# A change to a kernel

A Trainium2 kernel in Tile. Each change is traced through the code before it is run; then its result is given, and at the end why.

## The inputs

From the reference program:

~~~python
D_MODEL = 2048
BATCH = 1
SEQ = 256
DEPTH = 2
GRID_W = 64
MIX_WIDTH = D_MODEL
HALF = MIX_WIDTH // 2
HEAD_DIM = 128
NA_HEADS = HALF // HEAD_DIM
NA_WIN_ROWS_MAX = 8
NA_WIN_COLS = 16
HG_HEADS = HALF // HEAD_DIM
HG_EXPAND = 128
HG_FDIM = HG_HEADS * HG_EXPAND
HG_VDIM = HALF // HG_HEADS
HG_CHUNK = 64
POOL_WINDOWS = (2, 4, 8, 16)
POOL_GROUPS = len(POOL_WINDOWS)
POOL_GROUP_DIM = HALF // POOL_GROUPS
GQA_Q_HEADS = HALF // HEAD_DIM
GQA_KV_HEADS = 2
KV_W = GQA_KV_HEADS * HEAD_DIM
Q_BLOCK = 128
ROPE_THETA = 10000.0
FFN_HIDDEN = -(-8 * D_MODEL // (3 * 256)) * 256
AB_IN = 3 * HALF + 2 * HG_FDIM + HG_FDIM + 2 * HALF
CD_IN = HALF + HALF + 2 * KV_W
N_AB = (DEPTH + 1) // 2
N_CD = DEPTH // 2
DN_ALPHA = (2 * DEPTH) ** 0.25
DN_BETA = (8 * DEPTH) ** -0.25
LN_EPS = 1e-5
RMS_EPS = 1e-6
kernel_name = "hybrid_natten_hgrn2_pool_gqa_encoder"
_drawn_inputs = setup_inputs
def setup_inputs(seed: int = 0) -> dict:
    key = jax.random.key(seed)
    ks = jax.random.split(key, 19)
    n = jax.random.normal
    f32 = jnp.float32
    return {
        "x": n(ks[0], (BATCH, SEQ, D_MODEL), f32),
        "ab_w_in": n(ks[1], (N_AB, D_MODEL, AB_IN), f32) * D_MODEL ** -0.5,
        "ab_w_out": n(ks[2], (N_AB, MIX_WIDTH, D_MODEL), f32) * (MIX_WIDTH ** -0.5 * DN_BETA),
        "na_rpb": 0.1 * n(ks[3], (N_AB, NA_HEADS, 2 * NA_WIN_ROWS_MAX - 1, 2 * NA_WIN_COLS - 1), f32),
        "hg_lb_logits": 0.5 * n(ks[4], (N_AB, HG_FDIM), f32),
        "hg_norm_w": 1.0 + 0.1 * n(ks[5], (N_AB, HALF), f32),
        "cd_w_in": n(ks[6], (N_CD, D_MODEL, CD_IN), f32) * D_MODEL ** -0.5,
        "cd_w_out": n(ks[7], (N_CD, MIX_WIDTH, D_MODEL), f32) * (MIX_WIDTH ** -0.5 * DN_BETA),
        "pool_w": n(ks[8], (N_CD, POOL_GROUPS, POOL_GROUP_DIM, POOL_GROUP_DIM), f32) * POOL_GROUP_DIM ** -0.5,
        "pool_scale": 1.0 + 0.1 * n(ks[9], (N_CD, HALF), f32),
        "d_q_norm": 1.0 + 0.1 * n(ks[10], (N_CD, HEAD_DIM), f32),
        "d_k_norm": 1.0 + 0.1 * n(ks[11], (N_CD, HEAD_DIM), f32),
        "ln_mix_g": 1.0 + 0.1 * n(ks[12], (DEPTH, D_MODEL), f32),
        "ln_mix_b": 0.02 * n(ks[13], (DEPTH, D_MODEL), f32),
        "ffn_w_gate": n(ks[14], (DEPTH, D_MODEL, FFN_HIDDEN), f32) * D_MODEL ** -0.5,
        "ffn_w_up": n(ks[15], (DEPTH, D_MODEL, FFN_HIDDEN), f32) * D_MODEL ** -0.5,
        "ffn_w_down": n(ks[16], (DEPTH, FFN_HIDDEN, D_MODEL), f32) * (FFN_HIDDEN ** -0.5 * DN_BETA),
        "ln_ffn_g": 1.0 + 0.1 * n(ks[17], (DEPTH, D_MODEL), f32),
        "ln_ffn_b": 0.02 * n(ks[18], (DEPTH, D_MODEL), f32),
    }
def setup_inputs(seed=0):
    import zlib
    import numpy as np
    out = dict(_drawn_inputs(seed))
    spreads = {}
    factors = {'na_rpb': 8.0, 'hg_norm_w': 3.546, 'd_q_norm': 8.0, 'd_k_norm': 8.0, 'pool_scale': 2.727}
    for name, (base, spread) in spreads.items():
        noise = np.random.default_rng([zlib.crc32(name.encode()), seed]).standard_normal(out[name].shape)
        drawn = base * np.exp(spread * noise) if base else spread * noise
        out[name] = __import__('jax').numpy.asarray(drawn.astype(out[name].dtype))
    for name, factor in factors.items():
        out[name] = (out[name] * factor).astype(out[name].dtype)
    return out
~~~

## The kernel

This version passes the check below. Parts that the changes do not touch are left out, as marked.

~~~python
import math
from contextlib import ExitStack
import numpy as np
import concourse.bass as bass
import concourse.tile as tile
from concourse import mybir
from concourse._compat import with_exitstack
from concourse.masks import make_identity
F32 = mybir.dt.float32
F32R = mybir.dt.float32r
I32 = mybir.dt.int32
AF = mybir.ActivationFunctionType
ALU = mybir.AluOpType
PSUM = bass.MemoryType.PSUM
P = 128
T = 256
NT = T // P
D = 2048
KT = D // P
NCH = 512
HEADS = 8
HID = 5632
NHC = HID // NCH
GRID_W = 64
NA_COLS = 16
POOL_WINDOWS = (2, 4, 8, 16)
EDGE = max(POOL_WINDOWS) // 2
LEVELS = (1, 2, 4, 8, 16, 32, 64)
ALPHA = 4.0 ** 0.25
LN_EPS = 1e-5
RMS_EPS = 1e-6
QSCALE = 128 ** -0.5
FILL = -3.0e38
A_Q, A_K, A_V, H_Q, H_FF, H_FB, H_I, H_G = (8 * i for i in range(8))
def ab_plan():
    def chunk(kind, i):
        if kind in ("g", "v"):
            return [(H_G if kind == "g" else A_V) + 4 * i + a for a in range(4)]
        first, second = {"hgz": (H_FF, H_FB), "hgq": (H_Q, H_I), "qk": (A_Q, A_K)}[kind]
        return [first + 2 * i, first + 2 * i + 1, second + 2 * i, second + 2 * i + 1]
    return [((kind, i), chunk(kind, i)) for kind, i in AB_ORDER]
def cd_plan():
    return [
        ("kv", list(range(16, 20))),
        (("q", 0), list(range(8, 12))),
        (("q", 1), list(range(12, 16))),
        (("c", 0), list(range(0, 4))),
        (("c", 1), list(range(4, 8))),
    ]
AB_ORDER = (('hgz', 0), ('hgq', 0), ('hgz', 1), ('hgq', 1), ('g', 0), ('v', 0), ('qk', 0), ('qk', 1), ('hgz', 2), ('hgq', 2), ('hgz', 3), ('hgq', 3), ('v', 1), ('qk', 2), ('qk', 3), ('g', 1))
AB_OUT_GROUPS = (2, 0, 1, 3)
CD_OUT_GROUPS = (2, 0, 3, 1)
FIRST_STEP = 5
HELD = 6
FREE = 7
ROUNDS = (((2, 3), (0, 1)), ((4, 5), (2, 3)), ((6, 7), (4, 5)), ((8, 9), (6, 7)), ((10,), (8,)))
LAST = (9, 10)
SEVEN = (4, 5, 6, 7)
PLAIN = (0, 1, 2, 3)
GAPS = (2, 1, 1, 2)
@with_exitstack
def trunk(ctx: ExitStack, tc: tile.TileContext, a, out):
    nc = tc.nc
    mult, add, sub = ALU.mult, ALU.add, ALU.subtract
    cp = ctx.enter_context(tc.tile_pool(name="cp", bufs=1))
    wp = ctx.enter_context(tc.tile_pool(name="wp", bufs=1))
    ap_ = ctx.enter_context(tc.tile_pool(name="acts", bufs=1))
    sm = ctx.enter_context(tc.tile_pool(name="sm", bufs=4))
    banks = {}
    def open_banks(kind):
        if banks:
            banks["stack"].close()
        stack = ctx.enter_context(ExitStack())
        pool = stack.enter_context(tc.tile_pool(name="ps", bufs=1, space=PSUM, reuse_waits="tile"))
        banks.update(stack=stack, pool=pool, kind=kind)
    def bank(tag, bufs):
        return banks["pool"].tile([P, NCH], F32, tag=tag, name=tag, bufs=bufs)
    open_banks("uses")
    mhalf = cp.tile([P, 32], F32, name="mhalf")[:, :8]
    nc.gpsimd.memset(mhalf, -0.5)
    ident = cp.tile([P, P], F32, name="ident")
    make_identity(nc, ident)
    def acc():
        return bank("acc", 3 if banks["kind"] == "uses" else 4)
    def trp():
        return bank("tr", 2) if banks["kind"] == "uses" else bank("un", 4)
    def mxp():
        return bank("mx", 3)
    def transpose(o, src, eye):
        return nc.tensor.transpose(o, src, eye)
    def split(hi, lo, src):
        nc.scalar.copy(hi, src)
        return nc.vector.tensor_tensor(lo, src, hi.bitcast(F32), op=sub).ins
    pending = []
    rings = [(wp, 4)]
    turn = [0]
    def open_ring(pool, bufs):
        rings.append((pool, bufs))
        turn[0] = -12
    ahead = []
    held = [0]
    last_load = [None]
    low = []
    first = [True]
    idle_work = []
    def load_half(src, between=()):
        behind = ahead if held[0] > 0 else ()
        held[0] -= 1
        slots = [r for r in rings for _ in range(r[1])]
        pool, bufs = rings[0] if turn[0] < 0 else slots[turn[0] * 3 % len(slots) if len(slots) % 3 else turn[0] % len(slots)]
        turn[0] += 1
        with tc.high_priority(offset=400):
            raw = wp.tile([P, 2, NCH], F32, tag="raw", name="raw", bufs=4)
            hi = pool.tile([P, 2, NCH], F32R, tag="whi", name="whi", bufs=bufs)
            lo = pool.tile([P, 2, NCH], F32R, tag="wlo", name="wlo", bufs=bufs)
            parts = 1 + len(between)
            n = 2 // parts
            for i in range(parts):
# ... lines 119 to 125 left out
                with ExitStack() as order:
                    for ins in behind:
                        order.enter_context(tc.issue_after(ins))
                    low.append(split(hi[:, s, :], lo[:, s, :], raw[:, s, :]))
        return hi, lo
    def two(k):
        return k, k + 1
    later = []
    def half_done(n=1):
        for entry in list(later):
            entry[0] -= n
            if entry[0] <= 0:
                later.remove(entry)
                entry[1]()
    def mm_chunk(halves, lhs, outs, tok_major=False, after=None, before=None, seeded=False):
        n = len(halves)
        loaded = []
        def step():
            if next(pending[0], None) is None:
                pending.pop()
        def mms(i, tok, pin=False, kks=(0, 1)):
            hi, lo = loaded[i]
            for kk in kks:
                xh, xl = lhs(tok, halves[i][1][kk])
                to = halves[i][2] if len(halves[i]) > 2 else 0
                same = [j for j in range(n) if len(halves[j]) < 3 or halves[j][2] == to]
                first = i == same[0] and kk == 0
                last = i == same[-1] and kk == 1
                o = outs[tok][to] if len(halves[i]) > 2 else outs[tok]
                mm3(o, (xh, xl), (hi[:, kk, :], lo[:, kk, :]), first and not seeded, last, pin, skip_group_check=seeded)
        if tok_major:
            for i, half in enumerate(halves):
                src = half[0]
                if pending and i >= FREE:
                    held[0] = 1
                loaded.append(load_half(src))
            for tok in range(NT):
                for i in range(n):
                    if pending and i >= FIRST_STEP:
                        step()
                    mms(i, tok, True)
                    if pending and tok == 0:
                        held[0] = HELD
                while pending:
                    step()
                if after:
                    after(tok)
        else:
            for i, half in enumerate(halves):
                src = half[0]
                loaded.append(load_half(src, before(i) if before else ()))
                if i >= n // 2:
                    with tc.issue_after(low[-1]):
                        for work in idle_work[:2]:
                            work()
                    del idle_work[:2]
                for kks in ((0,), (1,)) if before and i == 0 else ((0, 1),):
                    for tok in range(NT):
                        mms(i, tok, kks=kks)
                half_done()
            if after:
                for tok in range(NT):
                    after(tok)
    def rstd_of(var, n, scale=None, eps=LN_EPS):
        r = sm.tile([P, 8], F32, tag="rstd", name="rstd", bufs=6)
        if scale is None:
            nc.vector.tensor_scalar(r[:, :n], var, eps, None, op0=add)
        else:
            nc.vector.tensor_scalar(r[:, :n], var, scale, eps, op0=mult, op1=add)
        nc.gpsimd.tensor_tensor(r[:, :n], r[:, :n], mhalf[:, :n], op=ALU.pow)
        return r
    def new_xT():
        xh = [ap_.tile([P, KT, P], F32R, tag=f"xTh{t}", name=f"xTh{t}") for t in range(NT)]
        xl = [ap_.tile([P, KT, P], F32R, tag=f"xTl{t}", name=f"xTl{t}") for t in range(NT)]
        return xh, xl
    def new_yT():
        yh = ap_.tile([P, 4, T], F32R, tag="yTh", name="yTh", bufs=4)
        yl = ap_.tile([P, 4, T], F32R, tag="yTl", name="yTl", bufs=4)
        return yh, yl
    def x_lhs(xT):
        return lambda tok, k: (xT[0][tok][:, k, :], xT[1][tok][:, k, :])
    def y_lhs(groups):
        def f(tok, k):
            g = groups[k // 4]
            s = slice(tok * P, (tok + 1) * P)
            return g[0][:, k % 4, s], g[1][:, k % 4, s]
        return f
    def transpose4(src, hi, lo, ahead_by=0):
        t = trp()
        for k in range(4):
            transpose(t[:, k * P : (k + 1) * P], src[:, k * P : (k + 1) * P], ident)
        v = t.rearrange("p (k t) -> p k t", k=4)
        with tc.high_priority(offset=ahead_by):
            return split(hi, lo, v)
    def split_tile(pool, shape, src, tag, bufs=1):
        hi = pool.tile(shape, F32R, tag=tag + "h", name=tag + "h", bufs=bufs)
        lo = pool.tile(shape, F32R, tag=tag + "l", name=tag + "l", bufs=bufs)
        if src is not None:
            split(hi, lo, src)
        return hi, lo
    def mm3(o, lhs, rhs, start, stop, pin=False, **more):
        for n, (a, b) in enumerate(((1, 0), (0, 0), (0, 1))):
            ins = nc.tensor.matmul(o, lhs[a], rhs[b], start=start and n == 0, stop=stop and n == 2, **more)
            if pin:
                tc.keep_in_program_order(ins)
    def at(pair, *ix):
        return pair[0][ix], pair[1][ix]
    def new_stats():
        return [sm.tile([P, 4, 6], F32, tag=f"st{t}", name=f"st{t}", bufs=1) for t in range(NT)]
    def residual_tools(res, gam, bet, betT, stats, defer=False):
        def seed(tok, n, psum, scale):
            with tc.high_priority(offset=400):
                nc.scalar.activation(psum, res[tok][:, n * NCH : (n + 1) * NCH], AF.Copy, scale=scale)
        def evac(tok, n, psum, keep=False):
            nc.vector.bn_stats(stats[tok][:, n, :], psum)
            if not keep:
                nc.scalar.copy(res[tok][:, n * NCH : (n + 1) * NCH], psum)
        def norm(tok, xT=None, out_rows=None, late={}):
            mv = sm.tile([P, 2], F32, tag="mv", name="mv", bufs=2)
            nc.vector.bn_aggr(mv, stats[tok])
            rstd = rstd_of(mv[:, 1:2], 1)
            def cols(j):
                s = slice(j * NCH, (j + 1) * NCH)
                return res[tok][:, s], gam[:, s], bet[:, s]
            def centre(j):
                r, g, _ = cols(j)
                return nc.vector.scalar_tensor_tensor(r, late.get(j, r), mv[:, 0:1], g, op0=sub, op1=mult)
            def scale(j):
                r, _, b = cols(j)
                return nc.vector.scalar_tensor_tensor(r, r, rstd[:, 0:1], b, op0=mult, op1=add)
            def store(j):
                nc.sync.dma_start(out_rows[tok * P : (tok + 1) * P, j * NCH : (j + 1) * NCH], cols(j)[0])
            if out_rows is None:
                for j in range(4):
                    dve = centre(j)
                for j in range(4):
                    r = cols(j)[0]
                    act = nc.scalar.activation(r, r, AF.Copy, scale=rstd[:, 0:1])
                ahead[:] = [dve.ins, act.ins]
                pending.append(flip(tok, xT))
            else:
                for j in (3, 0, 1):
                    tc.keep_in_program_order(centre(j))
                r, _, b = cols(3)
                nc.scalar.activation(r, r, AF.Copy, scale=rstd[:, 0:1])
                nc.gpsimd.tensor_tensor(r, r, b, op=add)
                for j in (0, 1, 2):
                    if j == 2:
                        tc.keep_in_program_order(centre(j))
                    tc.keep_in_program_order(scale(j))
                    store(j)
                store(3)
        def flip(tok, xT):
            for j in range(4):
                s = slice(j * NCH, (j + 1) * NCH)
                r = res[tok][:, s]
                with tc.high_priority(offset=1000):
                    t = mxp() if j % 2 else trp()
                    for k in range(4):
                        tc.keep_in_program_order(transpose(t[:, k * P : (k + 1) * P], r[:, k * P : (k + 1) * P], ident))
                    for part in range(2):
                        for k in range(4):
                            hi, lo = xT[0][tok][:, 4 * j + k, :], xT[1][tok][:, 4 * j + k, :]
                            tk, bk = t[:, k * P : (k + 1) * P], betT[:, 4 * j + k : 4 * j + k + 1]
                            if part == 0:
                                act = nc.scalar.activation(hi, tk, AF.Identity, bias=bk)
                            else:
                                dve = nc.vector.scalar_tensor_tensor(lo, tk, bk, hi.bitcast(F32), op0=add, op1=sub)
                if defer:
                    idle_work.append(lambda r=r, s=s: nc.vector.tensor_tensor(r, r, bet[:, s], op=add))
                else:
                    nc.gpsimd.tensor_tensor(r, r, bet[:, s], op=add)
                if j == 3:
                    ahead[:] = [dve.ins, act.ins]
                yield j
        return seed, evac, norm
    def load_gb(pool, i, which):
        g = pool.tile([P, D], F32, tag="gam", name="gam", bufs=1)
        b = pool.tile([P, D], F32, tag="bet", name="bet", bufs=1)
        nc.sync.dma_start(g, a[f"ln_{which}_g"][i : i + 1, :].to_broadcast([P, D]))
        nc.sync.dma_start(b, a[f"ln_{which}_b"][i : i + 1, :].to_broadcast([P, D]))
        bT = pool.tile([P, 64], F32, tag="betT", name="betT", bufs=1)[:, :KT]
        nc.sync.dma_start(bT, a[f"ln_{which}_bT"][i])
        return g, b, bT
    def out_proj(w, order, groups, res, gb):
        seed, evac, norm = residual_tools(res, *gb, new_stats(), True)
        lhs = y_lhs(groups)
        xT = new_xT()
        for n in range(4):
            outs = [acc() for _ in range(NT)]
            for tok in range(NT):
                seed(tok, n, outs[tok], ALPHA)
            halves = [(w[n, 2 * g + i], two(4 * g + 2 * i)) for g in order for i in range(2)]
            def after(tok):
                with tc.high_priority(offset=1000 if n == 3 else 0):
                    evac(tok, n, outs[tok], n == 3)
                    if n == 3:
                        norm(tok, xT, late={3: outs[tok]})
            mm_chunk(halves, lhs, outs, tok_major=(n == 3), after=after, seeded=True)
        return xT
    def forms_of(sp, xT, out):
        n = len(SEVEN)
        xs = sp.tile([P, NT, 2 * n, P], F32, tag="rs", name="xs", bufs=2)
        fs = sp.tile([P, 4, n, P], F32, tag="z", name="fs", bufs=1)
        yield
        for t in range(NT):
            s = slice(2 * SEVEN[0], 2 * SEVEN[0] + 2 * n)
            nc.vector.tensor_tensor(xs[:, t], xT[0][t][:, s, :].bitcast(F32), xT[1][t][:, s, :].bitcast(F32), op=add)
            yield
        x11, x12, x21, x22 = (xs[:, t, e : 2 * n : 2, :] for t in range(2) for e in range(2))
        e, f, g, h = (fs[:, i] for i in range(4))
        nc.vector.tensor_tensor(e, x22, x21, op=sub)
        nc.vector.tensor_tensor(f, e, x11, op=add)
        yield
        nc.vector.tensor_tensor(g, x11, x21, op=sub)
        nc.vector.tensor_tensor(h, x12, f, op=sub)
        yield
        hi, lo = split_tile(sp, [P, 4, n, P], fs, "fm")
        for i, p in enumerate(SEVEN):
            x = lambda t, k: (xT[0][t][:, k, :], xT[1][t][:, k, :])
            e, f, g, h = (at((hi, lo), slice(None), j, i) for j in range(4))
            out[p] = {"11": x(0, 2 * p), "12": x(0, 2 * p + 1), "22": x(1, 2 * p + 1), "e": e, "f": f, "g": g, "h": h}
    def load_seven(sp, src):
        with tc.high_priority(offset=400):
            raw = sp.tile([P, 4, NCH], F32, tag="rs", name="rs", bufs=2)
            hi = sp.tile([P, 4, NCH], F32R, tag="sh", name="sh", bufs=2)
            lo = sp.tile([P, 4, NCH], F32R, tag="sl", name="sl", bufs=2)
            zh = sp.tile([P, NCH], F32R, tag="zh", name="zh", bufs=4)
            zl = sp.tile([P, NCH], F32R, tag="zl", name="zl", bufs=4)
            z = sp.tile([P, 4, NCH], F32, tag="z", name="z", bufs=1)
            last_load[0] = nc.sync.dma_start(raw, src).ins
            nc.scalar.copy(hi[:, 0], raw[:, 0])
            nc.vector.tensor_tensor(z[:, :2], raw[:, 0:3:2], raw[:, 3:4].to_broadcast([P, 2, NCH]), op=add)
            nc.vector.tensor_tensor(z[:, 2], z[:, 0], raw[:, 2], op=add)
            nc.vector.tensor_tensor(z[:, 3], z[:, 2], raw[:, 1], op=add)
            nc.vector.tensor_tensor(lo[:, 0], raw[:, 0], hi[:, 0].bitcast(F32), op=sub)
            split(hi[:, 1:], lo[:, 1:], z[:, :3])
            split(zh, zl, z[:, 3])
        return lambda i: (hi[:, i, :], lo[:, i, :]), (zh, zl)
    BEGIN = ((0, "11", "c11"), (3, "f", "c12"), (1, "e", "c22"), (2, "g", "c21"))
    def unit(sp, w, lhs, forms, y, down, flips):
        def run(n):
            for _ in range(n):
                next(down, None)
        run(2)
        while flips:
            flips.pop(0)()
        b = {n: bank("un", 4) for n in ("c11", "c12", "c22", "c21")}
        edge = {}
        for i, (p, gap) in enumerate(zip(SEVEN, GAPS)):
# ... lines 376 to 378 left out
            if i == len(SEVEN) - 1:
                with tc.high_priority(offset=1000):
                    g0, g1 = (sp.tile([P, NCH], F32, tag=n, name=n, bufs=1) for n in ("g0", "g1"))
                    nc.scalar.copy(g0, b["c11"])
                    nc.vector.tensor_tensor(g1, b["c12"], g0, op=sub)
                    nc.vector.tensor_tensor(b["c12"], g1, b["c22"], op=sub)
# ... lines 385 to 389 left out
        def product(name, x, wt):
            left[name] -= 1
            mm3(b[name], x, wt, False, left[name] == 0, skip_group_check=True)
        for p, s in zip(PLAIN, SEVEN):
            hi, lo = load_half(w[s][:, 1:3])
# ... lines 395 to 398 left out
            for n, ks in ((0, (2 * p, 2 * p + 1)), (1, (2 * p + 1, 2 * p))):
                hi, lo = load_half(w[p][:, 2 * n : 2 * n + 2])
                for tok in range(NT):
                    for kk in range(2):
                        product(f"c{tok + 1}{n + 1}", lhs(tok, ks[kk]), (hi[:, kk, :], lo[:, kk, :]))
                half_done()
        with tc.high_priority(offset=1000):
            for tok in range(NT):
                g = sp.tile([P, NCH], F32, tag=f"g{tok}", name=f"g{tok}", bufs=1)
                nc.scalar.activation(g, b[f"c{tok + 1}1"], AF.Silu)
                nc.vector.tensor_tensor(g, g, b[f"c{tok + 1}2"], op=mult)
                s = slice(tok * P, (tok + 1) * P)
                flips.append(lambda g=g, s=s: transpose4(g, y[0][:, :, s], y[1][:, :, s], 1000))
    def down_steps(w, chunks, ys, res, start):
        lhs = y_lhs(ys)
        for n in range(4):
            outs = [acc() for _ in range(NT)]
            r = [res[tok][:, n * NCH : (n + 1) * NCH] for tok in range(NT)]
            fresh = start and n < 2
            if not fresh:
                with tc.high_priority(offset=400):
                    for tok in range(NT):
                        nc.scalar.activation(outs[tok], r[tok], AF.Copy, scale=ALPHA if start else 1.0)
            steps = [(c, ci, i) for ci, c in enumerate(chunks) for i in range(2)]
            for c, ci, i in steps:
                hi, lo = load_half(w[n, 2 * c + i])
                for tok in range(NT):
                    for kk in range(2):
                        begin = (c, i, kk) == (chunks[0], 0, 0)
                        end = (c, i, kk) == (chunks[-1], 1, 1)
                        x = lhs(tok, 4 * ci + 2 * i + kk)
                        mm3(outs[tok], x, (hi[:, kk, :], lo[:, kk, :]), fresh and begin, end, skip_group_check=not fresh)
                half_done()
                if (c, i) == (chunks[-1], 1):
                    for tok in range(NT):
                        if fresh:
                            nc.vector.scalar_tensor_tensor(r[tok], r[tok], ALPHA, outs[tok], op0=mult, op1=add)
                        else:
                            nc.scalar.copy(r[tok], outs[tok])
                yield
    def ffn(layer, xT, res, mix_pool, close_mix, keep, last):
        lhs = x_lhs(xT)
        w = a[f"gu{layer}"]
        def whole(c, first):
            gouts = [acc() for _ in range(NT)]
            sil = {}
            def silu(tok):
                if sps:
                    sil[tok] = sps[0].tile([P, NCH], F32, tag=f"g{tok}", name=f"g{tok}", bufs=1)
                else:
                    sil[tok] = mix_pool.tile([P, NCH], F32, tag="sil", name="sil", bufs=3)
                nc.scalar.activation(sil[tok], gouts[tok], AF.Silu)
            mm_chunk([(w[c, i][:, :2], (2 * i, 2 * i + 1)) for i in range(8)], lhs, gouts, tok_major=first, after=silu)
            uouts = [mxp() for _ in range(NT)]
            y = new_yT()
            def gated(tok):
                with tc.high_priority(offset=1000):
                    nc.vector.tensor_tensor(sil[tok], sil[tok], uouts[tok], op=mult)
                s = slice(tok * P, (tok + 1) * P)
                work = lambda: transpose4(sil[tok], y[0][:, :, s], y[1][:, :, s], 0 if first else 1000)
                if first:
                    later.append([4 + tok, work])
                else:
                    flips.append(work)
            mm_chunk([(w[c, i][:, 2:], (2 * i + 1, 2 * i)) for i in range(8)], lhs, uouts, after=gated)
            return y
        stack = ExitStack()
        forms, making, sps, flips = {}, [], [], []
        def make():
            with tc.issue_after(low[-1]):
                for _ in range(2):
                    if next(making[0], "end") == "end":
                        return
            later.append([1, make])
        def change_rooms():
            close_mix()
            sps.append(later_pool(stack, f"sp{layer}"))
            making.append(forms_of(sps[0], xT, forms))
            later.append([1, make])
        groups = {c: None for c in range(2)}
        groups[0] = whole(0, True)
        later.append([6, change_rooms])
        groups[1] = whole(1, False)
        open_banks("units")
        wd = a[f"down{layer}"]
        for units, chunks in ROUNDS:
            down = down_steps(wd, chunks, [groups[c] for c in chunks], res, chunks[0] == 0)
            for c in units:
                groups[c] = new_yT()
                unit(sps[0], w[c], lhs, forms, groups[c], down, flips)
        stack.close()
        open_banks("uses")
        cdp = None if last else keep("cdc")
        open_ring(keep(f"er{layer}"), 4)
        open_ring(later_pool(stack, f"e{layer}"), 3)
        turn[0] = 0
        fp = later_pool(stack, f"g{layer}")
        nxt = None if last else new_xT()
        stats = new_stats()
        seed, evac, _ = residual_tools(res, None, None, None, stats)
        yl = y_lhs([groups[c] for c in LAST])
        def some(ns, order):
            return [(wd[n, 2 * LAST[ci] + i], two(4 * ci + 2 * i), j) for ci, j, n in order for i in range(2)]
        def both(tok):
            for j in range(2):
                evac(tok, j, outs[tok][j])
        outs = [[acc(), None] for _ in range(NT)]
        for tok in range(NT):
            outs[tok][1] = mxp()
        for j in range(2):
            for tok in range(NT):
                seed(tok, j, outs[tok][j], 1.0)
        def before(i):
            if i == 2:
                while flips:
                    flips.pop(0)()
            return ()
        mm_chunk(some((0, 1), [(ci, j, j) for ci in range(2) for j in range(2)]), yl, outs, after=both, before=before, seeded=True)
        if cdp:
            consts.append(cdp)
        ends = [[None, None, acc(), mxp()] for _ in range(NT)]
        for j in (2, 3):
            for tok in range(NT):
                seed(tok, j, ends[tok][j], 1.0)
        norms = []
        def after(tok):
            if tok == 0:
                with tc.issue_after(last_load[0]):
                    norms.append(residual_tools(res, *load_gb(fp, layer, "ffn"), stats)[2])
            with tc.high_priority(offset=1000):
                for j in (2, 3):
                    evac(tok, j, ends[tok][j], True)
                norms[0](tok, nxt, out if last else None, {j: ends[tok][j] for j in (2, 3)})
        mm_chunk(some((2, 3), [(ci, j, j) for j in (2, 3) for ci in range(2)]), yl, ends, tok_major=True, after=after, seeded=True)
        rings.pop()
        stack.close()
        return nxt
    def attend(pool, probs, v_of):
        pts = []
        for p in probs:
            t = trp().rearrange("p (k q) -> p k q", k=NT)
            for kt in range(NT):
                for qt in range(NT):
                    transpose(t[:, kt, qt * P : (qt + 1) * P], p[:, qt, kt * P : (kt + 1) * P], ident)
            pts.append(split_tile(pool, [P, NT, T], t, "pt", 2))
        o = mxp().rearrange("p (h q) -> p h q", h=2)
        for h, pt in enumerate(pts):
            for kt in range(NT):
                mm3(o[:, h, :], v_of(h, kt), at(pt, slice(None), kt), kt == 0, kt == NT - 1)
        return o
    def exp_rows(pool, src, nm):
        e = pool.tile([P, NT, T], F32, tag="e", name="e", bufs=2)
        z = sm.tile([P, NT], F32, tag="z", name="z")
        for qt in range(NT):
            nc.scalar.activation(e[:, qt, :], src[:, qt, :], AF.Exp, bias=nm[:, qt : qt + 1], accum_out=z[:, qt : qt + 1])
        rz = sm.tile([P, NT], F32, tag="rz", name="rz")
        nc.vector.reciprocal(rz, z)
        for qt in range(NT):
            nc.vector.tensor_scalar(e[:, qt, :], e[:, qt, :], rz[:, qt : qt + 1], None, op0=mult)
        return e
    def ab_mixer(mp, xT, yT):
        x0s = [None]
        def load_x(i):
# ... lines 562 to 564 left out
            if i != 1:
                x0s[0] = mp.tile([P, NT, 4, P], F32, tag=("nat", "nat", "att", "obn")[i // 2], name="x0", bufs=2 - i // 4)
# ... lines 567 to 569 left out
            def part(tok):
                with tc.high_priority(offset=400):
                    tc.keep_in_program_order(nc.sync.dma_start(x0[:, tok, r], a["xT"][tok, :, s, :]))
                    split(xT[0][tok][:, s, :], xT[1][tok][:, s, :], x0[:, tok, r])
# ... lines 574 to 578 left out
        masks = mp.tile([P, len(LEVELS) + 1, P], I32, name="masks", bufs=1)
        colmask = mp.tile([P, GRID_W], F32, name="colmask", bufs=1)
        normw = mp.tile([P, HEADS * P], F32, name="normw", bufs=1)
        lg, ex, rs, lbp, lb, om = (sm.tile([P, HEADS], F32, name=n, bufs=1) for n in ("lg", "ex", "rs", "lbp", "lb", "om"))
        def constants_in():
            first[0] = False
            with tc.issue_after(last_load[0]):
                nc.sync.dma_start(lg, a["lb_logits"])
# ... lines 587 to 593 left out
            nc.vector.tensor_tensor(lb, lbp, lbp, op=sub)
            nc.vector.tensor_scalar(om, lb, -1.0, 1.0, op0=mult, op1=add)
        lhs = x_lhs(xT)
        obn, hg, vn = {}, {}, {}
        def pair(tag, bufs=2):
            return mp.tile([P, 2, T], F32, tag=tag, name=tag, bufs=bufs)
        def nat(outs, scale=None):
            t = mp.tile([P, NT, NCH], F32, tag="nat", name="nat", bufs=2)
            for tok in range(NT):
                if scale is None:
                    nc.scalar.copy(t[:, tok, :], outs[tok])
                else:
                    nc.scalar.activation(t[:, tok, :256], outs[tok][:, :256], AF.Copy, scale=scale)
                    nc.scalar.copy(t[:, tok, 256:], outs[tok][:, 256:])
            return t
        def pairT(t, col):
            q = trp().rearrange("p (h t) -> p h t", h=2)
            for h in range(2):
                for tok in range(NT):
                    transpose(
                        q[:, h, tok * P : (tok + 1) * P], t[:, tok, col + h * P : col + (h + 1) * P], ident
                    )
            return q
        def hgz(i, outs):
            t = nat(outs)
            st = {}
            for d, col in (("f", 0), ("b", 256)):
# ... lines 621 to 625 left out
                for h in range(2):
                    c = 2 * i + h
                    nc.vector.tensor_scalar(f[:, h, :], sg[:, h, :], om[:, c : c + 1], lb[:, c : c + 1], op0=mult, op1=add)
                    nc.vector.tensor_scalar(k[:, h, :], k[:, h, :], om[:, c : c + 1], None, op0=mult)
                st["P" + d], st["k" + d] = f, k
            hg[i] = st
        def hgq(i, outs):
            st = hg.pop(i)
            Pf, Pb, kf, kb = st["Pf"], st["Pb"], st["kf"], st["kb"]
            t = mp.tile([P, NT, 256], F32, tag="nat", name="natq", bufs=2)
            v = mp.tile([P, NT, 256], F32, tag="hv", name="hv", bufs=1)
            for tok in range(NT):
                nc.scalar.copy(t[:, tok, :], outs[tok][:, :256])
                nc.scalar.copy(v[:, tok, :], outs[tok][:, 256:])
            z = pairT(t, 0)
            sg = pair("sg", 1)
# ... lines 642 to 644 left out
            Qf, Qb = pair("Qf", 1), pair("Qb", 1)
            nc.gpsimd.memset(Qf, 1.0)
            nc.gpsimd.memset(Qb, 1.0)
            att = mp.tile([P, 2, 4, P], F32, tag="att", name="att", bufs=1)
            def scores(kk, qq, cross):
                m = mxp().rearrange("p (g t) -> p g t", g=4)
                for h in range(2):
                    for s in range(NT):
                        r = 1 - s if cross else s
                        nc.tensor.matmul(
                            m[:, 2 * h + s, :],
                            kk[:, h, s * P : (s + 1) * P],
                            qq[:, h, r * P : (r + 1) * P],
                            start=True,
                            stop=True,
                        )
                return m
            def mask(l):
                return masks[:, l : l + 1, :].to_broadcast([P, 4, P])
            for l, m in enumerate(LEVELS + (P,)):
                def cut(x, which):
                    return x.rearrange("p h (b w m) -> p (h b) w m", w=2, m=m)[:, :, which, :]
                qq, kk = pair("qq"), pair("kk")
                nc.vector.tensor_tensor(cut(qq, 1), cut(q, 1), cut(Pf, 1), op=mult)
# ... lines 669 to 672 left out
                if l == 0:
                    nc.scalar.copy(att[:, 0], r)
                elif m == P:
                    nc.scalar.copy(att[:, 1], r)
                else:
                    nc.vector.copy_predicated(att[:, 0], mask(l), r)
                if m < P:
                    g = 2 * T // (2 * m)
                    def total(x, which, e):
                        return cut(x, which)[:, :, e : e + 1].to_broadcast([P, g, m])
                    nc.vector.tensor_tensor(cut(Qf, 0), cut(Qf, 0), total(Pf, 1, m - 1), op=mult)
                    nc.vector.tensor_tensor(cut(Qb, 1), cut(Qb, 1), total(Pb, 0, 0), op=mult)
                    nc.vector.tensor_tensor(cut(Pf, 1), cut(Pf, 1), total(Pf, 0, m - 1), op=mult)
                    nc.vector.tensor_tensor(cut(Pb, 0), cut(Pb, 0), total(Pb, 1, 0), op=mult)
            kk = pair("kk")
            nc.vector.tensor_tensor(kk, kf, kb, op=add)
            nc.vector.copy_predicated(att[:, 0], mask(len(LEVELS)), scores(kk, q, False))
            o = mxp().rearrange("p (t h d) -> p t h d", t=NT, h=2)
            for tok in range(NT):
# ... lines 692 to 700 left out
            ss = sm.tile([P, 4], F32, tag="ss", name="ss")
            j = mp.tile([P, P], F32, tag="junk", name="junk", bufs=1)
# ... lines 703 to 707 left out
            if i % 2 == 0:
                obn[i // 2] = mp.tile([P, NT, NCH], F32, tag="obn", name="obn", bufs=1)
# ... lines 710 to 723 left out
        def gate(j, outs):
            for tok in range(NT):
                sg = mp.tile([P, NCH], F32, tag="gsg", name="gsg", bufs=1)
                nc.scalar.activation(sg, outs[tok], AF.Sigmoid)
                nc.vector.tensor_tensor(sg, sg, outs[tok], op=mult)
                nc.vector.tensor_tensor(sg, sg, obn[j][:, tok, :], op=mult)
                s = slice(tok * P, (tok + 1) * P)
                transpose4(sg, yT[2 + j][0][:, :, s], yT[2 + j][1][:, :, s])
        def vals(j, outs):
            vn[j] = split_tile(mp, [P, NT, NCH], None, "av")
            for tok in range(NT):
                split(vn[j][0][:, tok, :], vn[j][1][:, tok, :], outs[tok])
        def natten(i, outs):
# ... lines 737 to 740 left out
            for h in range(2):
                bias = mp.tile([P, NT, T], F32, tag="bias", name="bias", bufs=2)
# ... lines 743 to 748 left out
                bv = bias.rearrange("p q (j k) -> p (q j) k", k=GRID_W)
                nc.gpsimd.tensor_tensor(bv, bv, colmask[:, None, :].to_broadcast([P, 8, GRID_W]), op=add)
                biases.append(bias)
            for h in range(2):
                bias = biases[h]
                s_ps = mxp().rearrange("p (q k) -> p q k", q=NT)
                for qt in range(NT):
                    q = at(qT, slice(None), h, slice(qt * P, (qt + 1) * P))
                    mm3(s_ps[:, qt, :], q, at(kT, slice(None), h), True, True)
                mx = sm.tile([P, NT], F32, tag="mx", name="mx")
                for qt in range(NT):
                    nc.vector.tensor_tensor_reduce(
# ... lines 761 to 764 left out
                        scalar=FILL,
                        op0=add,
                        op1=ALU.max,
                        accum_out=mx[:, qt : qt + 1],
                    )
                nm = sm.tile([P, NT], F32, tag="nm", name="nm")
                nc.vector.tensor_scalar(nm, mx, -1.0, None, op0=mult)
                probs.append(exp_rows(mp, bias, nm))
            col = [((2 * i + h) % 4) * P for h in range(2)]
            o = attend(mp, probs, lambda h, kt: at(vn[i // 2], slice(None), kt, slice(col[h], col[h] + P)))
# ... lines 775 to 777 left out
        for c, ((kind, i), _) in enumerate(ab_plan()):
            outs = [acc() for _ in range(NT)]
            mm_chunk([(a["ab_in"][c, n], two(2 * n)) for n in range(8)], lhs, outs, before=load_x if c == 0 else None)
            if c == 0:
                constants_in()
            do[kind](i, outs)
    def cd_constants(pool):
        cc = pool.tile([P, NT, P], F32, name="cc", bufs=1)
        sn = pool.tile([P, NT, P], F32, name="sn", bufs=1)
# ... lines 787 to 789 left out
        for n in ("q", "k"):
            nw[n] = pool.tile([P, P], F32, name=f"nw{n}", bufs=1)
            nc.sync.dma_start(nw[n], a[f"d_{n}_norm"][0:1, :].to_broadcast([P, P]))
        nc.vector.tensor_scalar(nw["q"], nw["q"], QSCALE, None, op0=mult)
        pscale = pool.tile([P, 64], F32, name="pscale", bufs=1)[:, :8]
        nc.sync.dma_start(pscale, a["pool_scale"])
        rcount = pool.tile([P, 4, 2, EDGE], F32, name="rcount", bufs=1)
        nc.sync.dma_start(rcount, a["rcount"])
        band = pool.tile([P, 4, NT, T], F32R, name="band", bufs=1)
        for g in range(0, 4, 2):
            s = slice(g, g + 2)
            raw = wp.tile([P, 2, NT, T], F32, tag="raw", name="braw", bufs=4)
            nc.sync.dma_start(raw, a["band"][:, s])
            nc.scalar.copy(band[:, s], raw)
        return cc, sn, nw, pscale, rcount, band
    def cd_mixer(mp, consts, xT, yT):
        lhs = x_lhs(xT)
        st = {}
        def normed(src, nh, w, tok):
            ss = sm.tile([P, 4], F32, tag="ss", name="ss")
            j = mp.tile([P, P], F32, tag="junk", name="junk", bufs=1)
# ... lines 811 to 813 left out
            x = mp.tile([P, 4, P], F32, tag="rx", name="rx", bufs=2)
            for h in range(nh):
                nc.vector.scalar_tensor_tensor(x[:, h, :], src[:, h, :], rstd[:, h : h + 1], w, op0=mult, op1=mult)
            y = mp.tile([P, 4, P], F32, tag="ry", name="ry", bufs=1)
# ... lines 818 to 827 left out
            nc.vector.tensor_tensor(x[:, :nh], x[:, :nh], cc[:, tok : tok + 1, :].to_broadcast([P, nh, P]), op=mult)
            nc.vector.tensor_tensor(x[:, :nh], x[:, :nh], y[:, :nh], op=add)
            return x
        def kv(outs):
            v = split_tile(mp, [P, NT, 256], None, "dv")
            t = trp().rearrange("p (h t) -> p h t", h=2)
            for tok in range(NT):
                split(v[0][:, tok, :], v[1][:, tok, :], outs[tok][:, 256:])
                x = normed(outs[tok][:, :256].rearrange("p (h d) -> p h d", d=P), 2, nw["k"], tok)
                for h in range(2):
                    transpose(t[:, h, tok * P : (tok + 1) * P], x[:, h, :], ident)
            st["v"], st["kT"] = v, split_tile(mp, [P, 2, T], t, "dkT")
        def q(j, outs):
            qT = split_tile(mp, [P, 4, T], None, "dqT")
            for tok in range(NT):
                x = normed(outs[tok].rearrange("p (h d) -> p h d", d=P), 4, nw["q"], tok)
                t = trp().rearrange("p (h t) -> p h t", h=4)
                for h in range(4):
                    transpose(t[:, h, :], x[:, h, :], ident)
                split(qT[0][:, :, tok * P : (tok + 1) * P], qT[1][:, :, tok * P : (tok + 1) * P], t)
            return [lambda hp=hp: heads(j, qT, hp) for hp in range(2)]
        def heads(j, qT, hp):
            v, kT = st["v"], st["kT"]
            probs = []
            for h in range(2):
                s_ps = mxp().rearrange("p (q k) -> p q k", q=NT)
                for qt in range(NT):
                    qs = at(qT, slice(None), 2 * hp + h, slice(qt * P, (qt + 1) * P))
                    mm3(s_ps[:, qt, :], qs, at(kT, slice(None), j), True, True)
                nm = sm.tile([P, NT], F32, tag="nm", name="nm")
                nc.vector.tensor_reduce(nm, s_ps, axis=mybir.AxisListType.X, op=ALU.max, negate=True)
                probs.append(exp_rows(mp, s_ps, nm))
            o = attend(mp, probs, lambda h, kt: at(v, slice(None), kt, slice(j * P, (j + 1) * P)))
            split(yT[2 + j][0][:, 2 * hp : 2 * hp + 2, :], yT[2 + j][1][:, 2 * hp : 2 * hp + 2, :], o)
        def pool(j, outs):
# ... lines 863 to 865 left out
            for gg in range(2):
                g = 2 * j + gg
                pw = mp.tile([P, 2, T], F32, tag="pw", name="pw", bufs=2)
# ... lines 869 to 881 left out
                pt = mp.tile([P, 2, T], F32, tag="ppt", name="ppt", bufs=1)
# ... lines 883 to 898 left out
        waiting = []
        for c, (kind, _) in enumerate(cd_plan()):
            outs = [acc() for _ in range(NT)]
            mm_chunk([(a["cd_in"][c, n], two(2 * n)) for n in range(8)], lhs, outs, tok_major=(c == 0))
            if c == 0:
                with tc.issue_after(last_load[0]):
                    cc, sn, nw, pscale, rcount, band = cd_constants(consts.pop())
            if kind == "kv":
                kv(outs)
# ... lines 908 to 913 left out
            else:
                pool(kind[1], outs)
                while waiting:
                    waiting.pop()()
    xT = new_xT()
    yT = [new_yT() for _ in range(4)]
    with tc.tile_pool(name="wab", bufs=1) as wab:
        rings.append((wab, 2))
        with tc.tile_pool(name="ab", bufs=1) as mp:
            ab_mixer(mp, xT, yT)
    rings.pop()
    rp = ctx.enter_context(tc.tile_pool(name="res", bufs=1))
    res = [rp.tile([P, D], F32, name=f"res{t}") for t in range(NT)]
    for tok in range(NT):
        nc.sync.dma_start(res[tok], a["x"][tok * P : (tok + 1) * P, :])
    def later_pool(stack, name):
        return stack.enter_context(tc.tile_pool(name=name, bufs=1, reuse_waits="tile"))
    kept = ExitStack()
    def keep(name):
        return later_pool(kept, name)
    def layer_end(i, w, groups, yT, last):
        stack = ExitStack()
        open_ring(later_pool(stack, f"fr{i}"), 7 - 4 * i)
        fp = later_pool(stack, f"f{i}")
        def close():
            del rings[1:]
            stack.close()
            kept.close()
        xT = out_proj(w, groups, yT, res, load_gb(fp, i, "mix"))
        return ffn(i, xT, res, fp, close, keep, last)
# ... lines 944 to 946 left out
    with tc.tile_pool(name="cd", bufs=1, reuse_waits="tile") as mp:
# ... lines 948 to 950 left out
def constants():
# ... lines 952 to 957 left out
    colmask = np.tile(np.where(inside, 0.0, FILL), (2, 1)).astype(np.float32)
# ... lines 959 to 979 left out
    return {
# ... lines 981 to 983 left out
        "rcount": np.tile(rcount, (P, 1, 1, 1)),
# ... lines 985 to 987 left out
def pieces(w, blocks=None):
    k, n = w.shape
    if blocks is None:
        v = w.reshape(k // 256, 2, P, n // NCH, NCH).transpose(3, 0, 2, 1, 4)
    else:
        v = w.reshape(k // 256, 2, P, n // P, P)[:, :, :, blocks, :]
        v = v.reshape(k // 256, 2, P, n // NCH, NCH).transpose(3, 0, 2, 1, 4)
    return np.ascontiguousarray(v)
def pairs(gate, up):
    g, u = (w.reshape(KT // 2, 2, P, w.shape[1] // NCH, NCH).transpose(3, 0, 2, 1, 4) for w in (gate, up))
    return np.ascontiguousarray(np.concatenate([g, u[:, :, :, ::-1]], axis=3))
# ... lines 999 to 1002 left out
    shift = np.clip(col[None, :] - col[:, None] + NA_COLS - 1, 0, 2 * NA_COLS - 2)
# ... lines 1004 to 1030 left out
def build(nc, arrays):
    args = {}
    for name, v in arrays.items():
        t = nc.dram_tensor(name, v.shape, mybir.dt.from_np(v.dtype), kind="ExternalInput")
        args[name[3:]] = t.ap()
    out = nc.dram_tensor("out", (T, D), F32, kind="ExternalOutput").ap()
    with tile.TileContext(nc, schedule_with_timeline_sim=True) as tc:
        trunk(tc, args, out)
def kernel(**inputs):
    import concourse.bacc as bacc
    from concourse.bass_utils import run_bass_kernel_spmd
    arrays = layout(inputs)
    nc = bacc.Bacc("TRN2", target_bir_lowering=False, num_devices=1, dynamic_dma_scratch_size=1024)
    build(nc, arrays)
    r = run_bass_kernel_spmd(nc, [arrays], core_ids=[0])
    return r.results[0]["out"].reshape(1, T, D)
~~~

## The check

Each version is built for the chip and then run in the instruction-level simulator with its race detector on. The run must end, and the outputs must be finite and agree with the reference within bounds. A version can fail by a data race, a semaphore race, a deadlock, NaN or inf, wrong values, a read of memory that it has not written, or a refusal by the build. The simulator fills memory that was never written with NaN and refuses most reads of bytes that still belong to an earlier tile. Tile gives a tile its slot at its first write; tiles of one tag take their slots in the order in which the code first writes them, while other ready work may be reordered; a deadlock over slots is found when the kernel is built.

## Change 1, to the kernel above

~~~diff
--- before.py
+++ after.py
@@ -236,10 +236,15 @@
         def seed(tok, n, psum, scale):
             with tc.high_priority(offset=400):
                 nc.scalar.activation(psum, res[tok][:, n * NCH : (n + 1) * NCH], AF.Copy, scale=scale)
-        def evac(tok, n, psum, keep=False):
-            nc.vector.bn_stats(stats[tok][:, n, :], psum)
-            if not keep:
-                nc.scalar.copy(res[tok][:, n * NCH : (n + 1) * NCH], psum)
+        def evac(tok, n, psum, seeded, keep=False):
+            r = res[tok][:, n * NCH : (n + 1) * NCH]
+            if not seeded:
+                nc.vector.scalar_tensor_tensor(r, r, ALPHA, psum, op0=mult, op1=add)
+                nc.vector.bn_stats(stats[tok][:, n, :], r)
+            else:
+                nc.vector.bn_stats(stats[tok][:, n, :], psum)
+                if not keep:
+                    nc.scalar.copy(r, psum)
         def norm(tok, xT=None, out_rows=None, late={}):
             mv = sm.tile([P, 2], F32, tag="mv", name="mv", bufs=2)
             nc.vector.bn_aggr(mv, stats[tok])
@@ -299,9 +304,9 @@
                     ahead[:] = [dve.ins, act.ins]
                 yield j
         return seed, evac, norm
-    def load_gb(pool, i, which):
+    def load_gb(pool, i, which, shift=None):
         g = pool.tile([P, D], F32, tag="gam", name="gam", bufs=1)
-        b = pool.tile([P, D], F32, tag="bet", name="bet", bufs=1)
+        b = (shift or pool).tile([P, D], F32, tag="bet", name="bet", bufs=1)
         nc.sync.dma_start(g, a[f"ln_{which}_g"][i : i + 1, :].to_broadcast([P, D]))
         nc.sync.dma_start(b, a[f"ln_{which}_b"][i : i + 1, :].to_broadcast([P, D]))
         bT = pool.tile([P, 64], F32, tag="betT", name="betT", bufs=1)[:, :KT]
@@ -314,14 +319,15 @@
         for n in range(4):
             outs = [acc() for _ in range(NT)]
             for tok in range(NT):
-                seed(tok, n, outs[tok], ALPHA)
+                if n == 3:
+                    seed(tok, n, outs[tok], ALPHA)
             halves = [(w[n, 2 * g + i], two(4 * g + 2 * i)) for g in order for i in range(2)]
             def after(tok):
                 with tc.high_priority(offset=1000 if n == 3 else 0):
-                    evac(tok, n, outs[tok], n == 3)
+                    evac(tok, n, outs[tok], n == 3, n == 3)
                     if n == 3:
                         norm(tok, xT, late={3: outs[tok]})
-            mm_chunk(halves, lhs, outs, tok_major=(n == 3), after=after, seeded=True)
+            mm_chunk(halves, lhs, outs, tok_major=(n == 3), after=after, seeded=(n == 3))
         return xT
     def forms_of(sp, xT, out):
         n = len(SEVEN)
@@ -489,7 +495,8 @@
         stack.close()
         open_banks("uses")
         cdp = None if last else keep("cdc")
-        open_ring(keep(f"er{layer}"), 4)
+        shift = None if last else keep("shift")
+        open_ring(keep(f"er{layer}"), 4 if last else 3)
         open_ring(later_pool(stack, f"e{layer}"), 3)
         turn[0] = 0
         fp = later_pool(stack, f"g{layer}")
@@ -501,7 +508,7 @@
             return [(wd[n, 2 * LAST[ci] + i], two(4 * ci + 2 * i), j) for ci, j, n in order for i in range(2)]
         def both(tok):
             for j in range(2):
-                evac(tok, j, outs[tok][j])
+                evac(tok, j, outs[tok][j], True)
         outs = [[acc(), None] for _ in range(NT)]
         for tok in range(NT):
             outs[tok][1] = mxp()
@@ -509,9 +516,8 @@
             for tok in range(NT):
                 seed(tok, j, outs[tok][j], 1.0)
         def before(i):
-            if i == 2:
-                while flips:
-                    flips.pop(0)()
+            if i in (2, 3):
+                flips.pop(0)()
             return ()
         mm_chunk(some((0, 1), [(ci, j, j) for ci in range(2) for j in range(2)]), yl, outs, after=both, before=before, seeded=True)
         if cdp:
@@ -524,10 +530,10 @@
         def after(tok):
             if tok == 0:
                 with tc.issue_after(last_load[0]):
-                    norms.append(residual_tools(res, *load_gb(fp, layer, "ffn"), stats)[2])
+                    norms.append(residual_tools(res, *load_gb(fp, layer, "ffn", shift), stats, not last)[2])
             with tc.high_priority(offset=1000):
                 for j in (2, 3):
-                    evac(tok, j, ends[tok][j], True)
+                    evac(tok, j, ends[tok][j], True, True)
                 norms[0](tok, nxt, out if last else None, {j: ends[tok][j] for j in (2, 3)})
         mm_chunk(some((2, 3), [(ci, j, j) for j in (2, 3) for ci in range(2)]), yl, ends, tok_major=True, after=after, seeded=True)
         rings.pop()
~~~

### Trace

1. The diff, hunk by hunk.
   - `evac` gains `seeded`. Its unseeded branch adds `ALPHA * r` to the PSUM bank on the Vector engine, writes `res`, and runs `bn_stats` on `r`.
   - `load_gb` gains `shift`, so tag "bet" (2048 fp32, 8192 bytes per partition) can live in another pool.
   - `out_proj` seeds the "acc" banks only for n == 3. For n = 0..2 the matmuls carry `start`.
   - `ffn` opens a kept pool "shift" when not last, and `er{layer}` gets 3 buffers of "whi"/"wlo" instead of 4.
   - `both` passes `True` for `seeded`.
   - `before(i)` pops one flip at i = 2 and one at i = 3.
   - The FFN `after` passes `shift` and `defer = not last`, and gives `evac` one more `True`.

2. `evac` arguments. Does any call shift its meaning? `out_proj` passes `n == 3, n == 3`. `both` passes `True` with `keep=False`, so it still copies the bank to `res`. The FFN `after` passes `True, True`, as the old keep. All three callers match the new signature.

3. Unseeded branch. For n = 0, `mm_chunk(..., seeded=False)` gives `start=first and not seeded`, true for i = 0, kk = 0 and the first of the three products in `mm3`. The PSUM page of the Trainium skill says such a first matmul clears the bits of its bank and overwrites, so the recycled bank needs no seed. Each token has its own "acc" bank, so one group's start does not clear the other's bits. At n = 3 the seed writes the bank and no matmul has `start`. Do the bits stand set there? Earlier matmuls wrote all 512 columns of the "acc" banks, and those with `start` set them again, so the seed is added to. The value for n < 3 is `r * ALPHA + psum`, with one PSUM operand and SBUF for the rest, which is legal on Vector. `bn_stats` reads `r` after that write, a dependency Tile tracks. `norm` then reads `res` for j = 0..2 and the late bank for j = 3, so values agree.

4. Flips. How many entries stand when `before` runs? The last `ROUNDS` entry has one unit, 10; `unit` empties the list at its start and appends two at its end. Two pops at i = 2 and i = 3 empty it. The first reader of that group is ci = 1, which begins at i = 4 in `some((0, 1), ...)`. Both transposes are therefore written in code ahead of the reader.

5. Deferred bet add. `flip` appends four lambdas per token to `idle_work`. `norm(0)` is stepped inside the FFN's last tok-major chunk, `norm(1)` inside the cd "kv" chunk (`while pending: step()`). The next cd chunk, ("q", 0), is not tok-major: for i = 4..7 it runs two lambdas each, 8 in all, and the list empties. They read `bet`. With `shift` it sits in a pool on `kept`, closed only by `close()` in the FFN of layer 1. So its bytes live past the cd pool's opening. The adds reach `res` before the layer 1 seeds and evacuations in code order. `gam` is read only in `centre`, in code before `stack.close()`.

6. Space. "shift" adds 8192 bytes to `kept`. One ring buffer is [P, 2, 512] fp32, 4096 bytes for "whi" and 4096 for "wlo", 8192 together, and `er0` drops one. During cd the kept total is unchanged; at the end of the layer 0 FFN the "g0" pool is 8192 bytes smaller. There is no growth.

7. Ring slots in the layer 0 FFN's end. `rings` is wp 4, er0 3, e0 3, so 10 slots. 10 % 3 = 1, so the index is `turn * 3 % 10`, a permutation over any ten turns. The tok-major chunk of `some((2, 3), ...)` has 8 halves on turns 8..15: distinct slots, so no pool is asked for more than it has.

8. Ring slots in cd. `rings.pop()` removes e0, which leaves wp 4 and er0 3: 7 slots. The lines just before and inside the "cd" pool (944-946, 948-950) are partly left out; the printed lines show no further ring there. `cd_mixer` runs chunk c = 0 with `for n in range(8)` and `tok_major=(c == 0)`. How many halves must be live together? `mm_chunk` calls `load_half` for all eight first, then `for tok in range(NT)` reads all eight for tok 0, then all eight again for tok 1. Each half's slot is released only after its tok 1 matmuls. Eight are needed.

9. The picks by number. Turns are 16..23 (`turn[0] = 0`, then two chunks of eight), and 7 % 3 = 1:
   - 16: 48 % 7 = 6, er0
   - 17: 51 % 7 = 2, wp
   - 18: 54 % 7 = 5, er0
   - 19: 57 % 7 = 1, wp
   - 20: 60 % 7 = 4, er0
   - 21: 63 % 7 = 0, wp
   - 22: 66 % 7 = 3, wp
   - 23: 69 % 7 = 6, er0

   er0 is asked for four "whi" tiles with `bufs=3`. Before the change, 8 slots with `turn * 3 % 8` give 0, 3, 6, 1, 4, 7, 2, 5: four in each pool, an exact fit.

10. Can the eighth half wait its turn harmlessly? Its `hi` needs the slot of half 0, 2 or 4 in er0. The earliest of these frees after `mms(0, 1)`. `mms(i, tok, True)` pins each matmul with `tc.keep_in_program_order(ins)`, so `mms(0, 1)` stands after `mms(7, 0)`. `mms(7, 0)` reads half 7, whose split waits for the slot. The cycle is: split of half 7, release of half 0, tok 1 matmul of half 0, tok 0 matmul of half 7, split of half 7. The high priority of the load does not break it, since the slot does not exist.

11. Later users of the smaller ring. `layer_end(1)` opens fr1 with 7 - 4 = 3: slots 4 + 3 + 3 = 10, and 12 turns on wp first. Its tok-major chunks on this ring, n == 3 in `out_proj` and the first of `whole(0, True)` in `ffn`, fall on turns 12..19 and 20..27, each on distinct slots out of 10, so they would fit. The other cd chunks are not tok-major and release each half as they go.

12. Weighing. The arithmetic, flips, deferred adds and space hold on the printed lines. The one fault is the ring of 7 slots under a pinned chunk that holds 8 halves, in the cd "kv" chunk. It does not depend on the schedule, and Tile should meet it while allocating slots at build. The forecast is a deadlock; the doubt left is an unseen line that would add a ring for cd.

Verdict before the run: it deadlocks (chance of passing: 6 in 100).

### Result

The version deadlocked.

~~~text
DeadlockException: Deadlock detected!
Tile whi_10257 (needed by I-10260, InstTensorCopy from kernel.py::92) is waiting for a slot of tag 'whi' (without tag= or offset=, a tile's tag is its name) of pool 'er0' (bufs=3); all of that tag's slots are held by whi_10215, whi_10227, whi_10239.
Tile raw_10531 (needed by I-10534, InstDMACopy from kernel.py::122) is waiting for a slot of tag 'raw' (without tag= or offset=, a tile's tag is its name) of pool 'wp' (bufs=4); all of that tag's slots are held by raw_10256, raw_10477, raw_10495, raw_10513.
If the tiles on a line above must be live at the same time, raise bufs= for their tag or give some of them another tag.
  line 1050, in kernel: build(nc, arrays)
  line 1043, in build: with tile.TileContext(nc, schedule_with_timeline_sim=True) as tc:
~~~

## Trying a fix

Steps 8 to 10 found this fault. `whi_10257` is the eighth half of the "kv" chunk, due at turn 23 in pool 'er0' (bufs=3); `whi_10215`, `whi_10227` and `whi_10239` are its halves at turns 16, 18 and 20. The 'raw' line follows from it, since `raw_10256` cannot be split.

~~~diff
--- before.py
+++ after.py
@@ -307,5 +307,5 @@
     def load_gb(pool, i, which, shift=None):
         g = pool.tile([P, D], F32, tag="gam", name="gam", bufs=1)
-        b = (shift or pool).tile([P, D], F32, tag="bet", name="bet", bufs=1)
+        b = (shift or pool).tile([P, D], F32, tag="band" if shift else "bet", name="bet", bufs=1)
         nc.sync.dma_start(g, a[f"ln_{which}_g"][i : i + 1, :].to_broadcast([P, D]))
         nc.sync.dma_start(b, a[f"ln_{which}_b"][i : i + 1, :].to_broadcast([P, D]))
@@ -496,6 +496,6 @@
         open_banks("uses")
         cdp = None if last else keep("cdc")
-        shift = None if last else keep("shift")
-        open_ring(keep(f"er{layer}"), 4 if last else 3)
+        shift = cdp
+        open_ring(keep(f"er{layer}"), 4)
         open_ring(later_pool(stack, f"e{layer}"), 3)
         turn[0] = 0
~~~

`er0` again gives cd eight slots. `bet` takes the 8192-byte slot of `band` in "cdc", so the kept total equals the original's without a "shift" pool. New risk: the copies into `band` wait for the eight deferred adds of chunk ("q", 0) and hold two of four "raw" slots meanwhile. The other two carry that chunk's loads, so no cycle appears. The mixed dtypes of one tag and scheduling around the waiting copies leave some doubt. Chance of passing: 82 in 100.

The patched version passed the check.

The run confirms that eight slots serve the "kv" chunk and that `bet` and `band` can share one tag of "cdc"; the patched version was not run on a chip. The patch cures the fault. The deferred adds stay. What goes is the separate "shift" pool with its smaller ring, and the freedom to fill `band` before those adds have read `bet`. Neither hunk was tested alone.

## Why change 1 failed

The rule is in the code, and the message confirms it: tiles that must live together may not outnumber the slots their picks can reach under `bufs`. The token-major chunk needs eight halves at once, because its pinned order puts every tok 0 use before the first tok 1 use. Before the change, wp 4 and er0 4 gave exactly eight slots after `rings.pop()`, and the picks fell four to each pool.

On a chip. The build stops while the instructions are being ordered, so no program exists and nothing reaches a chip.

The trace in hindsight. The forecast was right. Steps 8 to 10 decided it, and they hold. Step 8 worked beside the left-out lines around the "cd" pool and said so; the exhausted er0 in the message closes step 12's doubt that an unseen ring might help. The build stopped before any values existed, so the failing version did not test them. The unseeded `evac` of step 3, the split flips of step 4 and the deferred adds of step 5 all stand in the patched version, which passed.

To carry over. When a change takes a buffer from a rotating ring that a later phase inherits, recount the slots left and map each turn to its pool, for every pinned token-major chunk that holds all its halves at once.
